# A change to a kernel

A Trainium2 kernel in Tile. Each change is traced through the code before it is run; then its result is given, and at the end why.

## The inputs

From the reference program:

~~~python
D_MODEL = 1024
BATCH = 1
SEQ = 1024
DEPTH = 1
HEAD_DIM = 64
SSM_WIDTH = 3 * D_MODEL // 8
FFT_WIDTH = D_MODEL // 4
ATT_WIDTH = D_MODEL - SSM_WIDTH - FFT_WIDTH
SSM_GROUP = 16
SSM_GROUPS = SSM_WIDTH // SSM_GROUP
SSM_STATE = 64
FFT_HEADS = FFT_WIDTH // HEAD_DIM
N_Q_HEADS = ATT_WIDTH // HEAD_DIM
N_KV_HEADS = 2
GQA_GROUP = N_Q_HEADS // N_KV_HEADS
KV_WIDTH = N_KV_HEADS * HEAD_DIM
IN_WIDTH = SSM_WIDTH + FFT_WIDTH + ATT_WIDTH + 2 * KV_WIDTH
WINDOW = 128
BLOCK = 128
KV_SPAN = 3 * BLOCK
D_FF = ((8 * D_MODEL // 3 + 255) // 256) * 256
DT_MIN = 1e-3
DT_MAX = 1e-1
RMS_EPS = 1e-6
NEG_INF = -1e30
N_ATT_HEADS = 8
ATT_HEAD_DIM = 64
ATT_WIDTH_2 = N_ATT_HEADS * ATT_HEAD_DIM
KV_LATENT = 128
IDX_HEADS = 4
IDX_DIM = 64
TOPK_MAX = 256
Q_BLOCK = 128
N_MLP_GROUPS = 8
MLP_GROUP_DIM = 64
MLP_WIDTH = N_MLP_GROUPS * MLP_GROUP_DIM
CHUNK = 128
MIX_WIDTH = ATT_WIDTH_2 + MLP_WIDTH
D_FF_2 = 2816
DEEPNORM_ALPHA = float((2 * DEPTH) ** 0.25)
LN_EPS = 1e-5
def setup_inputs(seed=0):
    out = dict(first_inputs(seed))
    for name, value in second_inputs(seed + 1).items():
        if name != "x":
            out[name + "_2"] = value
    return out
def setup_inputs(seed=0):
    import zlib
    import numpy as np
    out = dict(_drawn_inputs(seed))
    spreads = {}
    factors = {'lam_re': 6.665, 'kv_norm_g_2': 2.704}
    for name, (base, spread) in spreads.items():
        noise = np.random.default_rng([zlib.crc32(name.encode()), seed]).standard_normal(out[name].shape)
        drawn = base * np.exp(spread * noise) if base else spread * noise
        out[name] = __import__('jax').numpy.asarray(drawn.astype(out[name].dtype))
    for name, factor in factors.items():
        out[name] = (out[name] * factor).astype(out[name].dtype)
    return out
~~~

## The kernel

This version passes the check below. Parts that the changes do not touch are left out, as marked.

~~~python
from contextlib import ExitStack, contextmanager
from functools import partial
import numpy as np
import concourse.bass as bass
import concourse.tile as tile
from concourse import mybir
F32 = mybir.dt.float32
F32R = mybir.dt.float32r
I32 = mybir.dt.int32
AF = mybir.ActivationFunctionType
OP = mybir.AluOpType
AX = mybir.AxisListType.X
S = 1024
D = 1024
KT = 8
NF = 22
FF = 2816
ALPHA = float(2.0 ** 0.25)
LN_EPS = 1e-5
RMS_EPS = 1e-6
LAG = 2
TOPK_ORDER = [7, 3, 2, 6, 5, 4]
SPARSE_ORDER = [0, 1, 2, 3, 7, 4, 5, 6]
class Kern:
    def __init__(self, tc, A, C, out, ctx):
# ... lines 26 to 28 left out
        self.cst = ctx.enter_context(tc.tile_pool(name="cst", bufs=1))
        self.xt = ctx.enter_context(tc.tile_pool(name="xt", bufs=1))
        self.accp = ctx.enter_context(tc.tile_pool(name="accp", bufs=1))
        self.dram = ctx.enter_context(tc.tile_pool(name="dram", bufs=1, space=bass.MemoryType.DRAM))
        self.psA = ctx.enter_context(tc.tile_pool(name="psA", bufs=2, space=bass.MemoryType.PSUM))
        self.psB = ctx.enter_context(tc.tile_pool(name="psB", bufs=4, space=bass.MemoryType.PSUM))
        self.xh = self.xt.tile([128, KT, S], F32R, name="xh")
        self.xl = self.xt.tile([128, KT, S], F32R, name="xl")
        self.acc = self.accp.tile([128, 8, 1024], F32, name="acc")
        self.ident = self.cst.tile([128, 128], F32, name="ident")
        self.nc.sync.dma_start(out=self.ident, in_=C["ident"])
    @contextmanager
    def weights(self, raws, parts):
        with self.tc.tile_pool(name=f"wp{len(self.slots['raw'])}", bufs=1, reuse_waits="tile", side="right") as wp:
            had = {k: list(v) for k, v in self.slots.items()}
            for k, n in (("raw", raws), ("wh", parts), ("wl", parts)):
                self.slots[k] = [(wp, n)] * n + had[k]
            yield
            self.slots = had
    def slot(self, kind, shape, dt):
        s = self.slots[kind]
        s.append(s.pop(0))
        return s[-1][0].tile(list(shape), dt, name=kind, tag=kind, bufs=s[-1][1])
    def bankA(self, shape, dt=F32):
        return self.psA.tile(shape, dt, name="bA", tag="bA")
    def bankB(self, shape, dt=F32):
        return self.psB.tile(shape, dt, name="bB", tag="bB")
    def copy(self, out, in_, scale=None):
        if scale is None:
            self.nc.scalar.activation(out=out, in_=in_, func=AF.Copy)
        else:
            self.nc.scalar.activation(out=out, in_=in_, func=AF.Copy, scale=scale)
    def tt(self, out, a, b, op):
        self.nc.vector.tensor_tensor(out=out, in0=a, in1=b, op=op)
    def ts(self, out, a, s1, op0, s2=None, op1=None):
        if op1 is None:
            self.nc.vector.tensor_scalar(out=out, in0=a, scalar1=s1, scalar2=None, op0=op0)
        else:
            self.nc.vector.tensor_scalar(out=out, in0=a, scalar1=s1, scalar2=s2, op0=op0, op1=op1)
    def stt(self, out, a, s, b, op0, op1):
        self.nc.vector.scalar_tensor_tensor(out=out, in0=a, scalar=s, in1=b, op0=op0, op1=op1)
    def split(self, hi, lo, src):
        self.copy(hi, src)
        self.tt(lo, src, hi.bitcast(F32), OP.subtract)
    def mm3(self, out, wh, wl, xh, xl, start, stop):
        mm = self.nc.tensor.matmul
        mm(out, lhsT=wh, rhs=xh, start=start, stop=False)
        mm(out, lhsT=wh, rhs=xl, start=False, stop=False)
        mm(out, lhsT=wl, rhs=xh, start=False, stop=stop)
    def acc_tile(self, t, n=None):
        a = self.acc[:, t, :]
        return a if n is None else a.rearrange("p (n d) -> p n d", n=n)
    def raw(self, shape):
        return self.slot("raw", shape, F32)
    def load_cols(self, w, c0, n=256, eng=None):
        r = self.raw([128, KT, n])
        (eng or self.nc.sync).dma_start(out=r, in_=w[:, c0:c0 + n].rearrange("(k p) c -> p k c", p=128))
        return r
    def load_rows(self, w, r0, n=2):
        r = self.raw([128, n, 1024])
        self.nc.sync.dma_start(out=r, in_=w[r0:r0 + n * 128, :].rearrange("(k p) c -> p k c", p=128))
        return r
    def wsplit(self, src, shape):
        h, l = self.parts(shape)
        with self.tc.high_priority():
            self.split(h, l, src)
        return h, l
    def part(self, i, shape, dt=F32):
        return self.slot(("wh", "wl")[i], shape, dt)
    def parts(self, shape):
        return self.part(0, shape, F32R), self.part(1, shape, F32R)
    def rsqrt(self, pool, v, n, tag, y=None):
        if y is None:
            y = pool.tile([128, n], F32, name="rs_y", tag=tag + "y", bufs=2)
        t = pool.tile([128, n], F32, name="rs_t", tag=tag + "t", bufs=2)
        self.ts(t.bitcast(I32), v.bitcast(I32), 1, OP.logical_shift_right)
        self.ts(y.bitcast(I32), t.bitcast(I32), -1.0, OP.mult, float(0x5f3759df), OP.add)
        z = pool.tile([128, n], F32, name="rs_z", tag=tag + "z", bufs=2)
# ... lines 107 to 116 left out
    def down(self, gs, ws, first, after, tiles=range(8)):
# ... lines 118 to 135 left out
    def flush(self, t):
        while self.later and self.later[0][0] <= t:
            self.later.pop(0)[1]()
    def ffn(self, up, loads, w2, first, after, cut, early=None):
        def w2s(rd):
            return [self.wsplit(rd[:, j, :], [128, 1024]) for j in range(2)]
# ... lines 142 to 173 left out
    def gparts(self, pool):
        return (pool.tile([128, S], F32R, name="gh", tag="gh", bufs=3),
                pool.tile([128, S], F32R, name="gl", tag="gl", bufs=3))
    def hf(self, pool):
        return pool.tile([128, 2, 256], F32, name="hf", tag="hf", bufs=2)
    def t4(self, pool, bufs):
        return pool.tile([128, 1024], F32, name="t4", tag="t4", bufs=bufs)
    def swiglu(self, w1, w3, w2, ln, last, spill=None, early=None):
        tc, nc = self.tc, self.nc
        xh, xl = self.xh, self.xl
        with tc.tile_pool(name="ff", bufs=1, reuse_waits="tile") as pool:
# ... lines 185 to 208 left out
    def ln_rows(self, ln, scale=1.0):
        rows = self.raw([128, 2, 1024])
        for i in range(2):
            self.nc.gpsimd.dma_start(out=rows[:, i, :], in_=self.A[ln[i]].to_broadcast([128, 1024]))
        if scale != 1.0:
            self.copy(rows, rows, scale=scale)
        return rows[:, 0, :], rows[:, 1, :]
    def ln_apply(self, out, t, g, b, stats):
        z = self.acc[:, t, :]
        self.stt(out, z, stats[0][:, t, 0:1], g, OP.subtract, OP.mult)
        self.stt(out, out, stats[1][:, t:t + 1], b, OP.mult, OP.add)
    def ln_tail(self, pool, ln, eps, last, bufs=5):
        nc, acc = self.nc, self.acc
        gb = []
        mv = self.cst.tile([128, 8, 2], F32, name="mv", tag="mv", bufs=2)
        rstd = self.cst.tile([128, 8], F32, name="rstd", tag="rstd", bufs=2)
        self.stats = (mv, rstd)
        def after(t):
            st = pool.tile([128, 2, 6], F32, name="bst", tag="bst", bufs=2)
# ... lines 228 to 234 left out
            v = pool.tile([128, 2], F32, name="lnv", tag="lnv", bufs=2)
# ... lines 236 to 251 left out
    def vectors(self, parts, eng, pool):
        m = sum(k for _, k in parts)
        name = parts[0][0]
        cols = self.cst.tile([128, m], F32, name="cols_" + name)
        rows = pool.tile([m, 128], F32, name="rows_" + name)
# ... lines 257 to 264 left out
    def small_vectors(self):
        self.ones = self.cst.tile([128, 128], F32, name="ones")
        self.nc.vector.memset(self.ones, 1.0)
        self.col_at = {}
        self.vectors([("c", 8), ("g_pre_mix", 8), ("b_ada", 48)], self.nc.sync, self.cst)
    def col(self, name, k, n=1):
        return self.col_at[name][:, k:k + n]
    def mod_load(self, j, k, r, n=2, eng=None):
        (eng or self.nc.gpsimd).dma_start(out=r, in_=self.A["w_ada"][0, k * 128:(k + n) * 128, j * 1024:(j + 1) * 1024]
                               .rearrange("(k p) c -> p k c", p=128))
    def mod_add(self, a, r, k, eng=None):
        for i in range(r.shape[1]):
            cc = self.col("c", k + i)
            if eng:
                o = r[:, i, :] if k + i else a
                eng.tensor_tensor(out=o, in0=r[:, i, :], in1=cc.to_broadcast([128, 1024]), op=OP.mult)
                if k + i:
                    eng.tensor_tensor(out=a, in0=a, in1=o, op=OP.add)
            elif k + i == 0:
                self.ts(a, r[:, i, :], cc, OP.mult)
            else:
                self.stt(a, r[:, i, :], cc, a, OP.mult, OP.add)
    def mod_sum(self, j, out, a):
        ps = self.bankB([128, 8])
        for m in range(8):
            self.nc.tensor.matmul(ps[:, m:m + 1], lhsT=a[:, m * 128:(m + 1) * 128], rhs=self.ones[:, 0:1],
                                  start=True, stop=True)
        self.tt(out, ps, self.col("b_ada", 8 * j, 8), OP.add)
    def mod_steps(self, j, a, tile, eng=None, adder=None):
        for k in range(0, KT, 2):
            r = tile()
            self.mod_load(j, k, r, 2, eng or self.nc.sync)
            self.mod_add(a, r, k, adder)
            yield
    def mod_first(self, sh, sc, pool, room):
# ... lines 300 to 308 left out
        for k in range(0, 4, 2):
            r1.append(pool.tile([128, 2, 1024], F32, name="wa", tag="wa", bufs=2))
            self.mod_load(1, k, r1[-1])
        for k in range(4, KT):
            r1.append((room + [pool.tile([128, 1024], F32, name="wa7")])[k - 4][:, None, :])
# ... lines 314 to 317 left out
        cb = pool.tile([128, 8, 128], F32, name="modc")
# ... lines 319 to 339 left out
    def mod_row(self, g, gain, pool, name):
        self.tt(g, g, self.col(gain, 0, 8), OP.mult)
        ps = self.bankB([8, 128])
        self.nc.tensor.transpose(ps, g, self.ident)
        r = pool.tile([8, 128], F32, name="mrow", tag="mrow", bufs=2)
        self.copy(r, ps)
        d = self.dram.tile([1, 1024], F32, name=name)
        self.nc.gpsimd.dma_start(out=d.rearrange("o (r p) -> (o r) p", p=128), in_=r)
        return d
    def to_xt(self, xs, pair, xh, xl, pool, scale=None, bias=None, n=KT, at=0):
        nc = self.nc
        tk = slice(pair * 256, pair * 256 + 256)
# ... lines 352 to 366 left out
    def sumsq(self, out, x, junk):
        self.nc.scalar.activation(out=junk, in_=x, func=AF.Square, accum_out=out)
    def ssm_params(self, pool, tp):
        nc, A, tc = self.nc, self.A, self.tc
        tt, ts, stt = self.tt, self.ts, self.stt
        N = 24
        self.Bb = pool.tile([128, 2, N, 16], F32, name="Bb")
        self.PC = pool.tile([128, 2, N, 9], F32, name="PC")
        self.PB = pool.tile([128, 2, N, 8], F32, name="PB")
        self.Ta = pool.tile([128, 2, N, 16], F32, name="Ta")
        self.Tb = pool.tile([128, 2, N, 8], F32, name="Tb")
        self.rho = pool.tile([128, N], F32, name="rho")
        self.Ct = pool.tile([128, 3, 12, 16], F32, name="Ct")
        self.dsk = pool.tile([32, 12, 16], F32, name="dsk")
        n_t = [0]
        def tmp(dt=F32, shape=(128, N)):
            n_t[0] += 1
            return tp.tile(list(shape), dt, name=f"sp{n_t[0]}")
# ... lines 385 to 407 left out
        if True:
# ... lines 409 to 418 left out
            MAGIC = 12582912.0
# ... lines 420 to 476 left out
            PW = tmp(shape=(128, 2, N, 9))
# ... lines 478 to 482 left out
            def cmul(o, a, b, u, v):
                tt(u, a, b[0], OP.mult)
                tt(v, a[:, ::-1], b[1], OP.mult)
                tt(o[:, 0], u[:, 0], v[:, 0], OP.subtract)
                tt(o[:, 1], u[:, 1], v[:, 1], OP.add)
            def grow(T, at, m, b):
                cmul(T[:, :, :, at + m:at + 2 * m], T[:, :, :, at:at + m],
                     tuple(z[:, None, :, None].to_broadcast([128, 2, N, m]) for z in b), ub[:, :, :, :m],
                     vb[:, :, :, :m])
# ... lines 492 to 548 left out
    def ssm_input(self, b, ps, up):
        up = up.rearrange("p (s c) -> p s c", s=8)
        self.copy(up, ps.rearrange("p (c s) -> p s c", s=8)[:, ::-1, :])
        Ud = self.dram.tile([8, 16, 8, 128], F32, name=f"Ud{b}")
        self.nc.gpsimd.dma_start(out=Ud.rearrange("g c s k -> (g c) s k"), in_=up)
        return Ud
    def ssm(self, b, Ud, pool, yT):
        nc, tt = self.nc, self.tt
        q0, n0 = 4 * b, 8 * b
        n8 = slice(n0, n0 + 8)
        def T(shape, tag):
            return pool.tile(shape, F32, name=tag, tag=tag)
        cs, prep = T([128, 2, 8, 128], "cs"), T([128, 2, 8, 128], "RI")
        U, Tz = T([128, 8, 128], "U"), T([128, 8, 128], "T")
# ... lines 563 to 587 left out
        WC = T([128, 2, 2, 4, 9, 16], "WC")
        BD = Tz.rearrange("p a b -> p (a b)")[:, 0:512].rearrange("p (r n c) -> p r n c", r=2, n=8)
# ... lines 590 to 605 left out
        G = T([32, 4, 15, 16], "Gy")
# ... lines 607 to 622 left out
        Gd = self.dram.tile([4, 2, 16, 240], F32, name=f"Gd{b}")
# ... lines 624 to 627 left out
        RI = T([128, 2, 8, 128], "RI")
        R, I = RI[:, 0], RI[:, 1]
# ... lines 630 to 654 left out
        SS = T([128, 2, 8, 129], "WS")
# ... lines 656 to 701 left out
        def finish():
            self.tt(sg, sg, yT[m], OP.mult)
            self.split(ch[:, m, :], cl[:, m, :], sg)
        return finish
    def fft_weights(self, pool, tp):
        nc, C = self.nc, self.C
        self.cw = cw = pool.tile([128, 2, 2, 128], F32, name="cw")
        self.alt = pool.tile([128, 2], F32, name="alt")
        nc.gpsimd.dma_start(out=self.alt, in_=C["alt"])
        self.mid = pool.tile([128, 2, 2], F32, name="mid")
        nc.gpsimd.memset(cw, 0.0)
        wf = tp.tile([128, 2, 64], F32, name="wf")
        nc.gpsimd.dma_start(out=wf, in_=self.A["w_fft"][0].rearrange("(a h) d e -> (h d) a e", h=2))
        ph = tp.tile([128, 2, 128], F32, name="ph")
# ... lines 716 to 724 left out
        nc, C, tt = self.nc, self.C, self.tt
# ... lines 726 to 770 left out
    def stack(self, a, b, x):
        t, u = slice(0, 64), slice(64, 128)
        self.copy(a[t], x[t])
        self.copy(b[u], x[u])
        self.tt(a[u], x[t], a[t].bitcast(F32), OP.subtract)
        self.tt(b[t], x[u], b[u].bitcast(F32), OP.subtract)
    def window(self, qT, kz, v, ch, cl, pool, tile, glu, fill):
        nc, A, C = self.nc, self.A, self.C
        ba = pool.tile([128, 6, 384], F32, name="ba")
        nc.sync.dma_start(out=ba, in_=C["wbias"])
        sink = pool.tile([128, 6], F32, name="sink")
# ... lines 782 to 784 left out
        def scores(n, hs):
            kb = kbs[n]
            W = 128 * len(kb)
            off = (kb[0] - n + 1) * 128
            if n not in Ps:
                Ps[n] = tile()
                sts[n] = pool.tile([128, 5, 6], F32, name="st", tag="st", bufs=3)
            for h in hs:
# ... lines 793 to 796 left out
                nc.vector.tensor_tensor_reduce(out=Ps[n][:, h, :W], in0=ps[:, :W], in1=ba[:, h, off:off + W], scale=1.0,
                                               scalar=sink[:, h:h + 1], op0=OP.add, op1=OP.max,
                                               accum_out=sts[n][:, 0, h:h + 1])
        def offsets(n):
            st = sts[n]
            self.ts(st[:, 1, :], st[:, 0, :], -1.0, OP.mult)
            self.tt(st[:, 2, :], sink, st[:, 0, :], OP.subtract)
        def exps(n, hs):
            if n > 7:
                return
            P, st, W = Ps[n], sts[n], 128 * len(kbs[n])
            for h in hs:
                p = P[:, h, :W]
                nc.scalar.activation(out=p, in_=p, func=AF.Exp, bias=st[:, 1, h:h + 1], accum_out=st[:, 3, h:h + 1])
            if 5 in hs:
                nc.scalar.activation(out=st[:, 2, :], in_=st[:, 2, :], func=AF.Exp)
        def norm(n):
            P, st, W = Ps[n], sts[n], 128 * len(kbs[n])
            self.tt(st[:, 3, :], st[:, 3, :], st[:, 2, :], OP.add)
            nc.vector.reciprocal(out=st[:, 4, :], in_=st[:, 3, :])
            for h in range(6):
                p = P[:, h, :W]
                self.ts(p, p, st[:, 4, h:h + 1], OP.mult)
        scores(0, range(6))
        offsets(0)
# ... lines 822 to 828 left out
        for n in range(8):
# ... lines 830 to 832 left out
            def turn(i):
                if i >= len(kb):
                    return
                pt = self.bankA([128, 6, 128])
                for h in range(6):
                    nc.tensor.transpose(pt[:, h, :], P[:, h, i * 128:(i + 1) * 128], self.ident)
                PTs[i] = pool.tile([128, 6, 128], F32, name="PT", tag="PT", bufs=3)
                self.copy(PTs[i], pt)
            def out(i):
                if i >= len(kb):
                    return
                for kv in range(2):
                    r = slice(kv * 64, kv * 64 + 64)
                    nc.tensor.matmul(po[r].rearrange("p j q -> p (j q)"), lhsT=v[:, kb[i], r],
                                     rhs=PTs[i][:, 3 * kv:3 * kv + 3, :].rearrange("p j q -> p (j q)"),
                                     start=i == 0, stop=i == len(kb) - 1)
            def ahead(a):
                if N < 8:
                    scores(N, (a, a + 1))
# ... lines 852 to 873 left out
            self.copy(d, po)
            low = partial(self.tt, cl[:, 5:8, n * 128:(n + 1) * 128], po, d.bitcast(F32), OP.subtract)
        low()
    def proj(self, unit, xh, xl):
        h, l = unit
        ps = self.bankA([128, 2, 512])
        for half in range(2):
            c = slice(half * 512, half * 512 + 512)
            for k in range(KT):
                self.mm3(ps[:, half, :], h[:, k, :], l[:, k, :], xh[:, k, c], xl[:, k, c], k == 0, k == KT - 1)
        return ps
    def flat(self, ps):
        return ps.rearrange("p a n -> p (a n)")
    def first(self, gs, sh, pool, room):
# ... lines 888 to 895 left out
        def compute():
            next(mods)
            with self.tc.manual_schedule(engines={mybir.EngineType.DVE}):
                self.first_norm([self.acc_tile(t) for t in range(8)], pool, [self.bankA([128, 1024]) for _ in range(8)])
                next(mods)
                self.stt(gs, gs, 1.0, self.col("g_pre_mix", 0, 8), OP.add, OP.mult)
            for h in range(2):
                for k in range(0, KT, 2):
                    for p in (2 * h, 2 * h + 1):
                        self.to_xt([self.acc_tile(2 * p + t)[:, k * 128:] for t in range(2)], p, xh, xl, pool,
                                   gs[:, k:], sh[:, k:], 2, k)
        return compute
    def mixer1(self):
# ... lines 909 to 911 left out
        f8 = lambda name: cst.tile([128, 8], F32, name=name)
        gs, sh, self.gs_f, self.sh_f = f8("gs_m"), f8("sh_m"), f8("gs_f"), f8("sh_f")
        W = {}
        with tc.tile_pool(name="py", bufs=1, reuse_waits="tile") as py:
            yT = [py.tile([128, 1024], F32, name=f"yT{b}") for b in range(3)]
            with tc.tile_pool(name="fp", bufs=1, reuse_waits="tile") as fp:
                with tc.tile_pool(name="p1", bufs=1, reuse_waits="tile") as pp:
                    with tc.tile_pool(name="sp", bufs=1, reuse_waits="tile") as sp:
                        with tc.tile_pool(name="n1", bufs=1, reuse_waits="tile") as pool:
# ... lines 921 to 933 left out
                    def unit(r, j):
                        return self.flat(self.proj(self.wsplit(r[:, :, j * 128:(j + 1) * 128], [128, KT, 128]), xh, xl))
                    Ud = []
                    for b in range(3):
                        Ud.append(self.ssm_input(b, unit(wu[b // 2], b % 2), self.acc_tile(b)))
                    with tc.tile_pool(name="ssm", bufs=1, reuse_waits="tile") as pool:
                        for b in range(3):
# ... lines 941 to 970 left out
                with tc.tile_pool(name="att", bufs=1, reuse_waits="tile") as pool:
                    def probs():
                        return pool.tile([128, 6, 384], F32, name="P", tag="P", bufs=3)
                    def row_pair():
                        return probs().rearrange("p h k -> p (h k)")[:, :2048].rearrange("p (a c) -> p a c", a=2)
                    probs()
                    ma = [pool.tile([128, 1024], F32, name=f"ma{j}") for j in range(3)]
                    E = mybir.EngineType
                    def steps():
                        for j in range(2):
                            yield from self.mod_steps(2 + j, ma[j], row_pair, nc.sync)
                    gt = pool.tile([128, 8], F32, name="gt")
                    def fill():
                        for j, o in enumerate((gt, self.sh_f)):
                            self.mod_sum(2 + j, o, ma[j])
                            yield
                        r = self.out_rows((3, 4), self.raw([128, 2, 1024]))
                        for i, k in enumerate((3, 4)):
                            W[k] = self.wsplit(r[:, i, :], [128, 1024])
                            yield
                    mods = steps()
                    fills = fill()
                    with tc.manual_schedule(engines={E.DVE}):
                        for n in (6, 1, 1):
                            next(fft)
                            for _ in range(n):
                                next(mods)
                    for _ in self.mod_steps(4, ma[2], lambda: self.raw([128, 2, 1024]), adder=nc.gpsimd):
                        pass
                    wg = pool.tile([128, 3, 384], F32, name="wg")
                    nc.sync.dma_start(out=wg, in_=A["w_glu"][0].rearrange("(k p) c -> p k c", p=128))
                    with tc.manual_schedule(engines={E.DVE, E.PE, E.Activation}):
                        self.window(qT, kz, v, ch, cl, pool, probs, partial(self.ssm_glu, yT, ch, cl, wg), fills)
                    self.mod_sum(4, self.gs_f, ma[2])
# ... lines 1005 to 1007 left out
    def first_norm(self, xs, pool, junk=None):
        ss = pool.tile([128, len(xs)], F32, name="ss", tag="ss", bufs=2)
        for i, x in enumerate(xs):
            self.sumsq(ss[:, i:i + 1], x, junk[i] if junk else self.t4(pool, 2))
        self.ts(ss, ss, 1.0 / D, OP.mult, RMS_EPS, OP.add)
        r = self.rsqrt(pool, ss, len(xs), "fn")
        for i, x in enumerate(xs):
            if junk:
                self.copy(x, x, scale=r[:, i:i + 1])
            else:
                self.ts(x, x, r[:, i:i + 1], OP.mult)
    def residual(self, y, gt, x, out, pool, tag, bufs=5, scratch=None):
        ss = pool.tile([128, 1], F32, name="rss", tag=tag + "s", bufs=2)
        if scratch is None:
            scratch = junk = self.t4(pool, bufs)
        else:
            junk = y
        self.sumsq(ss, y, scratch)
        self.ts(ss, ss, 1.0 / D, OP.mult, RMS_EPS, OP.add)
        r = self.rsqrt(pool, ss, 1, tag)
        self.stt(junk, y, r[:, 0:1], gt, OP.mult, OP.mult)
        self.tt(out, junk, x, OP.add)
    def out_rows(self, ks, r):
        w = self.A["w_out"][0]
        for i, k in enumerate(ks):
            if k < 5:
                self.nc.sync.dma_start(out=r[:, i, :], in_=w[k * 128:(k + 1) * 128, :])
            else:
                for a in range(2):
                    r0 = 640 + 64 * (k - 5 + 3 * a)
                    self.nc.sync.dma_start(out=r[a * 64:a * 64 + 64, i, :], in_=w[r0:r0 + 64, :])
        return r
    def mixer1_out(self, W):
        tc, nc, A = self.tc, self.nc, self.A
        ch, cl = self.xh, self.xl
        self.x1d = self.dram.tile([S, D], F32, name="x1d")
        order = (3, 4, 5, 6, 7, 0, 1, 2)
        with tc.tile_pool(name="wo", bufs=1, reuse_waits="tile") as pool:
            for n in range(2, KT, 2):
                ks = order[n:n + 2]
                r = self.out_rows(ks, self.raw([128, 2, 1024]))
                for i, k in enumerate(ks):
# ... lines 1050 to 1052 left out
                    W[k] = (pool.tile([128, 1024], F32R, name=f"oh{k}"), pool.tile([128, 1024], F32R, name=f"ol{k}"))
                    self.split(*W[k], r[:, i, :])
            gt = pool.tile([128, 1024], F32, name="gtr")
            nc.gpsimd.dma_start(out=gt, in_=self.gt_row.to_broadcast([128, 1024]))
            xs = []
            for t in range(8):
                x = self.acc_tile(t)
                nc.gpsimd.dma_start(out=x, in_=A["x"][0, t * 128:(t + 1) * 128, :])
                tk = slice(t * 128, (t + 1) * 128)
                ps = self.bankA([128, 2, 512])
                for half in range(2):
                    c = slice(half * 512, half * 512 + 512)
                    for i, k in enumerate(order):
                        h, l = W[k]
                        nc.tensor.matmul(ps[:, half, :], lhsT=ch[:, k, tk], rhs=h[:, c], start=i == 0, stop=False)
                        nc.tensor.matmul(ps[:, half, :], lhsT=ch[:, k, tk], rhs=l[:, c], start=False, stop=False)
                        nc.tensor.matmul(ps[:, half, :], lhsT=cl[:, k, tk], rhs=h[:, c], start=False, stop=i == 7)
                self.residual(self.flat(ps), gt, x, x, pool, "r1", 2)
                nc.gpsimd.dma_start(out=self.x1d[tk, :], in_=x)
                xs.append(x)
                if t % 2:
                    self.first_norm(xs[t - 1:t + 1], pool)
                    self.later.append((t + LAG, lambda t=t: self.to_xt(xs[t - 1:t + 1], t // 2, ch, cl, pool, self.gs_f,
                                                                       self.sh_f)))
                self.flush(t)
            self.flush(99)
    def ffn1(self):
# ... lines 1080 to 1082 left out
        with tc.tile_pool(name="ffc", bufs=1, reuse_waits="tile") as pool:
            cw = pool.tile([128, 176], F32, name="cw")
            rows = pool.tile([88, 2, 128], F32, name="cwr")
# ... lines 1086 to 1093 left out
            def conv(u, ps, j, a, e):
                nc.scalar.activation(out=u[:, a:e], in_=ps[:, a:e], func=AF.Identity, scale=cw[:, 44 + j:45 + j],
                                     bias=cw[:, 132 + j:133 + j])
                b = max(a, 1)
                self.stt(u[:, b:e], ps[:, b - 1:e - 1], cw[:, j:j + 1], u[:, b:e], OP.mult, OP.add)
                self.stt(u[:, b - 1:e - 1], ps[:, b:e], cw[:, 88 + j:89 + j], u[:, b - 1:e - 1], OP.mult, OP.add)
            def up(f, rg, rv):
# ... lines 1101 to 1103 left out
                def mm(i, half):
                    c = slice(half * 512, half * 512 + 512)
                    h, l = us[i]
                    for k in range(KT):
                        self.mm3(ps[i][:, half, :], h[:, k, :], l[:, k, :], xh[:, k, c], xl[:, k, c], k == 0,
                                 k == KT - 1)
                def glu(a, e):
                    g, v = uv
                    nc.scalar.activation(out=g[:, a:e], in_=g[:, a:e], func=AF.Gelu_apprx_tanh)
                    self.tt(g[:, a:e], g[:, a:e], v[:, a:e], OP.mult)
                    self.split(gh[:, a:e], gl[:, a:e], g[:, a:e])
                def begin():
                    us.extend(self.wsplit(r[:, :, j:j + 128], [128, KT, 128]) for r in (rg, rv))
                def whole():
# ... lines 1118 to 1122 left out
                    for i, c in enumerate((f, NF + f)):
                        if f:
                            ps.append(self.bankA([128, 2, 512]))
                            mm(i, 0)
                        mm(i, 1)
                        uv.append(self.t4(pool, 5))
                        conv(uv[i], self.flat(ps[i]), c, 0, 1024)
                    glu(0, 1024)
                def one():
                    begin()
                    for i, c in enumerate((f, NF + f)):
                        ps.append(self.bankA([128, 2, 512]))
                        mm(i, 0)
                        uv.append(self.t4(pool, 5))
                        conv(uv[i], self.flat(ps[i]), c, 0, 512)
                    glu(0, 384)
                def two():
                    for i, c in enumerate((f, NF + f)):
                        mm(i, 1)
                        conv(uv[i], self.flat(ps[i]), c, 512, 1024)
                    glu(384, 1024)
# ... lines 1144 to 1146 left out
            def early(f):
                if f == 0:
                    ma.append(pool.tile([128, 1024], F32, name="ma"))
                    for _ in self.mod_steps(5, ma[0], lambda: self.raw([128, 2, 1024])):
                        pass
                elif f == 8:
                    g = pool.tile([128, 8], F32, name="gt")
                    self.mod_sum(5, g, ma[0])
                    self.gt_row = self.mod_row(g, "g_post_ffn", pool, "gt_f")
            gt = []
            scr = pool.tile([128, 1024], mybir.dt.bfloat16, name="scr")
            def tail(t):
                if t == 0:
                    gt.append(self.raw([128, 1024]))
                    nc.gpsimd.dma_start(out=gt[0], in_=self.gt_row.to_broadcast([128, 1024]))
                x = self.t4(pool, 5)
                nc.gpsimd.dma_start(out=x, in_=self.x1d[t * 128:(t + 1) * 128, :])
                self.residual(acc[:, t, :], gt[0], x, x, pool, "r2", scratch=scr)
                self.copy(acc[:, t, :], x, scale=2.0 * ALPHA)
                pair.append(x)
                if t % 2:
                    xs = pair[-2:]
                    self.later.append((t + LAG, lambda: self.to_xt(xs, t // 2, xh, xl, pool)))
            self.ffn(up, lambda f: (self.load_cols(wu, f * 128), self.load_cols(wu, FF + f * 128)), A["w_down"][0],
                     True, tail, 3, early)
    def mixer2(self):
# ... lines 1173 to 1175 left out
        tt, ts, stt, copy = self.tt, self.ts, self.stt, self.copy
# ... lines 1177 to 1182 left out
        E = mybir.EngineType
        with tc.tile_pool(name="p2", bufs=1, reuse_waits="tile") as p2:
            cc = self.raw([128, 2048])
            cn, cT = cc[:, :1024].rearrange("p (t c) -> p t c", t=8), cc[:, 1024:]
            uk, uv = cc[:, :512], cc[:, 512:1024]
            wi = p2.tile([128, 8, 4], F32, name="wi")
            with tc.tile_pool(name="p3", bufs=1, reuse_waits="tile") as p3, \
                    tc.manual_schedule(engines={E.PE, E.DVE, E.Activation}):
                sc = p3.tile([128, n], F32, name="sc")
                caus = p3.tile([128, 3, 128], F32, name="caus")
                nc.gpsimd.dma_start(out=caus, in_=C["caus"])
                junk = p3.tile([128, 1024], mybir.dt.bfloat16, name="junk")
                c0 = p3.tile([128, 6], F32, name="c0")
                kvg = p2.tile([128, 128], F32, name="kvg")
                nc.gpsimd.dma_start(out=kvg, in_=A["kv_norm_g_2"].to_broadcast([128, 128]))
                def cut(r):
                    return self.wsplit(r, [128, KT, 128])
                def proj(u):
                    return self.flat(self.proj(u, xh, xl))
                def turned(x):
                    ps = self.bankA([128, 8, 128])
                    for t in range(8):
                        tp(ps[:, t, :], x[:, t * 128:(t + 1) * 128], ident)
                    return ps
                def count(b, out, v, op):
                    nc.vector.tensor_scalar(out=junk[:, :(b + 1) * 128], in0=sc[:, off[b]:off[b] + (b + 1) * 128],
                                            scalar1=v, scalar2=None, op0=op, op1=OP.add, accum_out=out)
                r = self.load_cols(w, 896, 68)
                h, l = self.parts([128, KT, 128])
# ... lines 1212 to 1223 left out
                for i in range(2):
                    tt(kl[i * 64:i * 64 + 64], kd, kh[0:64].bitcast(F32), OP.subtract)
                iq = p3.tile([128, 4, 1024], F32R, name="iq", tag="q")
                u1 = cut(r[:, :, 128:256])
# ... lines 1228 to 1235 left out
                def index(b, hd):
                    W = (b + 1) * 128
                    s = sc[:, off[b]:off[b] + W]
                    ps = self.products(iq[:, hd, b * 128:(b + 1) * 128], hd % 2, kh, kl, W)
                    rl = p3.tile([128, 1024], F32, name="rl", tag="rl", bufs=2)
                    nc.scalar.activation(out=rl[:, :W].rearrange("p (a n) -> p a n", a=1 + (W > 512)), in_=ps,
                                         func=AF.Relu, scale=0.125)
                    if hd == 0:
                        ts(s, rl[:, :W], wi[:, b, 0:1], OP.mult)
# ... lines 1245 to 1250 left out
                def latent():
# ... lines 1252 to 1263 left out
                    sq = p3.tile([128, 1024], F32, name="sq", tag="rl", bufs=2).rearrange("p (t c) -> p t c", t=8)
                    nc.gpsimd.tensor_tensor(out=sq, in0=cn, in1=cn, op=OP.mult)
                    yield
                    ss = p2.tile([128, 8], F32, name="css")
# ... lines 1268 to 1280 left out
                def zload(q):
                    zr[q] = self.load_cols(w, 964 + 256 * q, 256)
                    zw[q] = []
                def zcut(q):
                    i = len(zw[q])
                    zw[q].append(self.wsplit(zr[q][:, 4 * i:4 * i + 4, :], [128, 4, 256]))
                def zt(q, t):
                    tk = slice(t * 128, (t + 1) * 128)
                    ps = self.bankB([128, 256])
                    for k in range(KT):
                        hh, ll = (x[:, k % 4, :] for x in zw[q][k // 4])
                        self.mm3(ps, xh[:, k, tk], xl[:, k, tk], hh, ll, k == 0, k == KT - 1)
                    nc.scalar.activation(out=acc[:, t, q * 256:(q + 1) * 256], in_=ps, func=AF.Gelu_apprx_tanh)
                zload(2)
                lat = latent()
                S = [(b, hd) for hh in (0, 2) for b in (7, 6, 5, 4, 3, 2) for hd in (hh, hh + 1)]
# ... lines 1297 to 1309 left out
                gb = p3.tile([128, 1024], F32, name="ggb", tag="rl", bufs=2)
# ... lines 1311 to 1316 left out
                Q = []
                qr, qu = {}, {}
                def qload(i):
                    qr[i] = self.load_cols(w, 256 * i, 256)
                def qcut(j):
                    qu[j] = cut(qr[j // 2][:, :, j % 2 * 128:j % 2 * 128 + 128])
                def queries(j):
                    if not Q:
                        Q.append(p3.tile([128, 4, 1024], F32, name="Q", tag="q"))
# ... lines 1326 to 1336 left out
                def do(f, *a):
                    steps.append(partial(f, *a))
                def chunk(f, *a):
                    do(f, *a)
                    steps.append(None)
                order = [(2, t) for t in range(2, 8)] + [(q, t) for q in (3, 0, 1) for t in range(8)]
                nxt = {2: 3, 3: 0, 0: 1}
# ... lines 1344 to 1369 left out
                PACE = 0.78
# ... lines 1371 to 1384 left out
                def keys(j):
                    ps = self.bankA([128, 2, 512])
                    for a in range(2):
                        mm(ps[:, a, :], lhsT=uk[:, j * 128:(j + 1) * 128], rhs=cT[:, a * 512:a * 512 + 512],
                           start=True, stop=True)
                    ab = self.parts([128, 1024])
                    self.stack(*ab, self.flat(ps))
                    K.extend(ab)
                def values(m):
                    ps = self.bankB([128, 512])
                    mm(ps, lhsT=cT[:, m * 128:(m + 1) * 128], rhs=uv, start=True, stop=True)
                    copy(v[m], ps)
# ... lines 1397 to 1406 left out
    def products(self, q, odd, kh, kl, W):
        mm = self.nc.tensor.matmul
        ps = self.bankA([128, 2, 512])
        r = slice(odd * 64, odd * 64 + 64)
        n = 1 + (W > 512)
        L = W // n
        for a in range(n):
            k = slice(a * L, a * L + L)
            mm(ps[:, a, :L], lhsT=q, rhs=kh[:, k], start=True, stop=False)
            mm(ps[:, a, :L], lhsT=q[r], rhs=kl[r, k], start=False, stop=True)
        return ps[:, :n, :L]
    def topk(self, sc, off, caus, c0, count, pool):
        nc = self.nc
        tt, ts, stt = self.tt, self.ts, self.stt
        B = TOPK_ORDER
# ... lines 1422 to 1424 left out
        nt = pool.tile([128, 18], F32, name="nt")
        nc.gpsimd.dma_start(out=nt, in_=self.C["nt511"])
        n = [0]
        def sm(m=6, dt=F32):
            n[0] += 1
            return pool.tile([128, m], dt, name=f"tk{n[0]}")
        junk2 = pool.tile([128, 1024], mybir.dt.bfloat16, name="junk2")
# ... lines 1432 to 1436 left out
        def flip(i, b):
            if i < 3:
                ts(sl[b], sl[b], sg[:, i:i + 1], OP.mult)
            else:
                self.copy(sl[b], sl[b], scale=sg[:, i:i + 1])
            tt(dg[b], dg[b], keep, OP.min)
# ... lines 1443 to 1449 left out
        for bit in range(30, -1, -1):
            ts(cand, v, 1 << bit, OP.bitwise_or)
            for i, b in enumerate(B):
# ... lines 1453 to 1455 left out
                else:
                    nc.scalar.activation(out=junk2[:, :(b + 1) * 128], in_=sl[b], func=AF.Sign, scale=-1.0, bias=cf,
                                         accum_out=ct[:, i:i + 1])
            yield
            tt(ok, ct, lim, OP.is_le)
# ... lines 1461 to 1463 left out
        for g in range(2):
# ... lines 1465 to 1481 left out
            for i, b in reversed(list(enumerate(gB))):
                W = (b + 1) * 128
# ... lines 1484 to 1486 left out
                e = pool.tile([128, 1024], F32, name="tke", tag="rl", bufs=2)
                cum = pool.tile([128, 1024], F32, name="tkc", tag="rl", bufs=2)
# ... lines 1489 to 1492 left out
                stt(sl[b], sl[b], vf[:, i:i + 1], e[:, :W], OP.is_gt, OP.add)
                nc.scalar.activation(out=sl[b], in_=sl[b], func=AF.Copy, scale=1e30, bias=-1e30)
                yield
        yield
    def gmlp(self, pool, wr, gb):
        nc, A, C, acc = self.nc, self.A, self.C, self.acc
        wx = pool.tile([128, 10, 128], F32, name="wx", tag="q")
# ... lines 1500 to 1509 left out
        bs = pool.tile([128, 8], F32, name="bs")
# ... lines 1511 to 1513 left out
        mv = pool.tile([128, 8, 2], F32, name="gmv")
        v = pool.tile([128, 8], F32, name="gv")
        yield
        for t in range(8):
            st = pool.tile([128, 6], F32, name="gst", tag="gst", bufs=2)
            nc.vector.bn_stats(out=st, in_=acc[:, t, 512:])
            nc.vector.bn_aggr(out=mv[:, t, :], in_=st)
            if t == 3:
                yield
# ... lines 1523 to 1525 left out
        for t in range(8):
            x = acc[:, t, 512:]
            self.ts(x, x, mv[:, t, 0:1], OP.subtract, r[:, t:t + 1], OP.mult)
            nc.gpsimd.tensor_tensor(out=x, in0=x, in1=g, op=OP.mult)
            nc.gpsimd.tensor_tensor(out=x, in0=x, in1=b, op=OP.add)
# ... lines 1531 to 1542 left out
    def sparse(self, sc, off, caus, Q, K, v, fill, room, pool):
        nc, xh, xl, copy = self.nc, self.xh, self.xl, self.copy
        mm = nc.tensor.matmul
        U = [(b, j) for b in SPARSE_ORDER for j in range(4)]
        half = (slice(0, 64), slice(64, 128))
        ql, sts, rcs, pos = {}, {}, {}, {}
        def prep(b, hh):
            js, tk = slice(2 * hh, 2 * hh + 2), slice(b * 128, (b + 1) * 128)
            ql[b, hh] = l = pool.tile([128, 2, 128], F32R, name="ql", tag="ql", bufs=2)
            for x, r in zip((xh[:, js, tk], xl[:, js, tk]), half):
                for d in half:
                    nc.vector.tensor_copy(out=x[d], in_=Q[r, js, tk])
                self.tt(l[r], Q[r, js, tk], x[r].bitcast(F32), OP.subtract)
        def score(u, o):
            if u >= len(U):
                return
            b, j = U[u]
            hd = 2 * j + o
            W = (b + 1) * 128
            n = 1 + (W > 512)
            L = W // n
            r = half[o]
            if not o:
                sts[u] = pool.tile([128, 4, 2], F32, name="sst", tag="sst", bufs=5)
            st = sts[u][:, :, o:o + 1]
            ps = self.bankA([128, 2, 512])
            for a in range(n):
                k = slice(a * L, a * L + L)
                mm(ps[:, a, :L], lhsT=(xh, xl)[o][:, j, b * 128:(b + 1) * 128], rhs=K[hd][:, k], start=True, stop=False)
                mm(ps[:, a, :L], lhsT=ql[b, j // 2][r, j % 2, :], rhs=K[hd][r, k], start=False, stop=True)
            if b < 2:
                bias = caus[:, 1 - b:2, :].rearrange("p a b -> p (a b)")
            else:
                bias = sc[:, off[b]:off[b] + W]
            p = self.acc_tile(hd)[:, :W]
            nc.vector.tensor_tensor_reduce(out=p.rearrange("p (a n) -> p a n", a=n), in0=ps[:, :n, :L],
                                           in1=bias.rearrange("p (a n) -> p a n", a=n), scale=1.0, scalar=-3.0e38,
                                           op0=OP.add, op1=OP.max, accum_out=st[:, 0])
            self.ts(st[:, 1], st[:, 0], -1.0, OP.mult)
            nc.scalar.activation(out=p, in_=p, func=AF.Exp, bias=st[:, 1], accum_out=st[:, 2])
        def sums(u):
            if u >= len(U):
                return
            st = sts[u]
            nc.vector.reciprocal(out=st[:, 3, :], in_=st[:, 2, :])
            rcs[u] = pool.tile([128, 2, 64], F32, name="rc", tag="rc", bufs=5)
            nc.gpsimd.tensor_copy(out=rcs[u], in_=st[:, 3, :, None].to_broadcast([128, 2, 64]))
        steps = [(u, m) for u, (b, j) in enumerate(U) for m in range(0, b + 1, 2)]
        PT = room.rearrange("p (s i o q) -> p s i o q", s=4, i=2, o=2)
        def turn(s):
            if s >= len(steps):
                return
            u, m = steps[s]
            b, j = U[u]
            n = min(2, b + 1 - m)
            pt = self.bankB([128, 2, 2, 128])
            for i in range(n):
                for o in range(2):
                    nc.tensor.transpose(pt[:, i, o, :], self.acc_tile(2 * j + o)[:, (m + i) * 128:(m + i + 1) * 128],
                                        self.ident)
            d = PT[:, s % 4, :n]
            if s % 4 == 3:
                nc.vector.tensor_copy(out=d, in_=pt[:, :n])
            else:
                copy(d, pt[:, :n])
        def out(s):
            u, m = steps[s]
            b, j = U[u]
            if not m:
                pos[u] = self.bankB([128, 512])
            for i in range(min(2, b + 1 - m)):
                for o in range(2):
                    hd = 2 * j + o
                    mm(pos[u][half[o], :128], lhsT=v[m + i][:, hd * 64:hd * 64 + 64], rhs=PT[:, s % 4, i, o, :],
                       start=m + i == 0, stop=m + i == b)
        def finish(u):
            b, j = U[u]
            tk = slice(b * 128, (b + 1) * 128)
            po = pos[u]
            nc.tensor.transpose(po[:, 128:256], rcs[u].rearrange("p v d -> p (v d)"), self.ident)
            rb = pool.tile([128, 128], F32, name="rb", tag="rb", bufs=2)
            nc.vector.tensor_copy(out=rb, in_=po[:, 128:256])
            self.tt(rb, po[:, :128], rb, OP.mult)
            copy(xh[:, j, tk], rb)
            self.tt(xl[:, j, tk], rb, xh[:, j, tk].bitcast(F32), OP.subtract)
        prep(SPARSE_ORDER[0], 0)
        prep(SPARSE_ORDER[0], 1)
        yield
        for u in range(3):
            for o in range(2):
                score(u, o)
            sums(u)
        turn(0)
        turn(1)
        for s, (u, m) in enumerate(steps):
            b, j = U[u]
            if not m and j % 2 == 0 and u + 4 < len(U):
                nb, nj = U[u + 4]
                prep(nb, nj // 2)
            if not m:
                score(u + 3, 0)
            turn(s + 2)
            if m == b // 4 * 2:
                score(u + 3, 1)
                sums(u + 3)
            out(s)
            if m + 2 > b:
                finish(u)
                if u % 4 == 1:
                    next(fill, None)
    def mixer2_out(self):
# ... lines 1654 to 1656 left out
        for _ in range(1):
            self.slots['raw'].append(self.slots['raw'].pop(0))
        with tc.tile_pool(name="wo2", bufs=1, reuse_waits="tile") as pool:
            W = []
            for k in range(0, KT, 2):
                r = self.load_rows(w, k * 128)
                for i in range(2):
                    if k + i < 4:
                        W.append(self.wsplit(r[:, i, :], [128, 1024]))
                    else:
                        h = pool.tile([128, 1024], F32R, name=f"oh{k + i}")
                        l = pool.tile([128, 1024], F32R, name=f"ol{k + i}")
                        self.split(h, l, r[:, i, :])
                        W.append((h, l))
            stats = self.stats
            g1, b1 = self.ln_rows(("ln1_g_2", "ln1_b_2"), ALPHA)
            tail = self.ln_tail(pool, ("ln2_g_2", "ln2_b_2"), LN_EPS, False, 4)
            for t in range(8):
                tk = slice(t * 128, (t + 1) * 128)
                nc.sync.dma_start(out=acc[:, t, :], in_=self.x2d[tk, :])
                ps = self.bankA([128, 2, 512])
                for half in range(2):
                    c = slice(half * 512, half * 512 + 512)
                    for k in range(KT):
                        h, l = W[k]
                        nc.tensor.matmul(ps[:, half, :], lhsT=xh[:, k, tk], rhs=h[:, c], start=k == 0, stop=False)
                        nc.tensor.matmul(ps[:, half, :], lhsT=xh[:, k, tk], rhs=l[:, c], start=False, stop=False)
                        nc.tensor.matmul(ps[:, half, :], lhsT=xl[:, k, tk], rhs=h[:, c], start=False, stop=k == 7)
                z = acc[:, t, :]
                self.ln_apply(z, t, g1, b1, stats)
# ... lines 1687 to 1690 left out
    def run(self):
        with self.weights(2, 2):
            W = self.mixer1()
            with self.weights(1, 2):
                self.mixer1_out(W)
                self.rest()
    def rest(self):
        A = self.A
        self.ffn1()
        self.x2d = self.dram.tile([S, D], F32, name="x2d")
# ... lines 1701 to 1704 left out
        def early(f):
            if f:
                return
            g, b = self.ln_rows(("ln2_g_2", "ln2_b_2"), 2.0 * ALPHA)
            for t in range(8):
                self.ln_apply(self.acc[:, t, :], t, g, b, stats)
        self.swiglu(A["ffn2_w1_2"][0], A["ffn2_w3_2"][0], A["ffn2_w2_2"][0], ("ln3_g_2", "ln3_b_2"), True,
                    early=early)
def constants():
# ... lines 1714 to 1722 left out
    alt = np.tile((-1.0) ** np.arange(128)[:, None], (1, 2))
# ... lines 1724 to 1732 left out
    return {
        "caus": caus,
        "nt511": np.concatenate([last + q - 510, np.tile(np.repeat([[-1, -2]], 3), (128, 1)),
                                 np.tile(last + 128 + [0, 0, 0, 1, 1, 1], (128, 1))], 1).astype(f),
        "tri": (kk[:, None] <= kk[None, :]).astype(f),
        "ident": np.eye(128, dtype=f),
        "m16": np.tile(np.eye(16, dtype=f), (2, 1)),
# ... lines 1740 to 1743 left out
_INS = [
# ... lines 1745 to 1750 left out
def kernel(**inputs):
# ... lines 1752 to 1756 left out
    A = {n: nc.dram_tensor("in_" + n, a.shape, F32, kind="ExternalInput").ap() for n, a in arrays.items()}
    C = {n: nc.dram_tensor("const_" + n, a.shape, F32, kind="ExternalInput").ap() for n, a in consts.items()}
    out = nc.dram_tensor("out", (1, S, D), F32, kind="ExternalOutput").ap()
# ... lines 1760 to 1767 left out
~~~

## The check

Each version is built for the chip and then run in the instruction-level simulator with its race detector on. The run must end, and the outputs must be finite and agree with the reference within bounds. A version can fail by a data race, a semaphore race, a deadlock, NaN or inf, wrong values, a read of memory that it has not written, or a refusal by the build. The simulator fills memory that was never written with NaN and refuses most reads of bytes that still belong to an earlier tile. Tile gives a tile its slot at its first write; tiles of one tag take their slots in the order in which the code first writes them, while other ready work may be reordered; a deadlock over slots is found when the kernel is built. The race detector takes semaphore waits and drains, with what follows from them, as order. Queue order serves between TensorE's matmuls and transposes, except in the row-tile case below; on another engine it does not order a compute instruction's write after an earlier compute instruction's read, whatever the distance. It also counts as data races, when nothing orders them, two engines on one PSUM bank and 32-partition quadrant, reads included; two matmuls from different row tiles of one tiling mode into one bank and quadrant; and two Pool instructions in which different Q7 cores both read or both write the same 16 partitions, the cores being counted from each operand's start partition. A wait on an engine's compute instruction covers its earlier compute instructions. Most reads of SBUF or PSUM bytes last written under another tensor's name are refused, padding included.

## Change 1, to the kernel above

~~~diff
--- before.py
+++ after.py
@@ -1187,7 +1187,7 @@
             uk, uv = cc[:, :512], cc[:, 512:1024]
             wi = p2.tile([128, 8, 4], F32, name="wi")
             with tc.tile_pool(name="p3", bufs=1, reuse_waits="tile") as p3, \
-                    tc.manual_schedule(engines={E.PE, E.DVE, E.Activation}):
+                    tc.manual_schedule(engines={E.PE, E.DVE, E.Activation, E.Pool}):
                 sc = p3.tile([128, n], F32, name="sc")
                 caus = p3.tile([128, 3, 128], F32, name="caus")
                 nc.gpsimd.dma_start(out=caus, in_=C["caus"])
@@ -1551,8 +1551,8 @@
             ql[b, hh] = l = pool.tile([128, 2, 128], F32R, name="ql", tag="ql", bufs=2)
             for x, r in zip((xh[:, js, tk], xl[:, js, tk]), half):
                 for d in half:
-                    nc.vector.tensor_copy(out=x[d], in_=Q[r, js, tk])
-                self.tt(l[r], Q[r, js, tk], x[r].bitcast(F32), OP.subtract)
+                    nc.gpsimd.tensor_copy(out=x[d], in_=Q[r, js, tk])
+                nc.gpsimd.tensor_tensor(out=l[r], in0=Q[r, js, tk], in1=x[r].bitcast(F32), op=OP.subtract)
         def score(u, o):
             if u >= len(U):
                 return
@@ -1579,10 +1579,10 @@
                                            in1=bias.rearrange("p (a n) -> p a n", a=n), scale=1.0, scalar=-3.0e38,
                                            op0=OP.add, op1=OP.max, accum_out=st[:, 0])
             self.ts(st[:, 1], st[:, 0], -1.0, OP.mult)
-            nc.scalar.activation(out=p, in_=p, func=AF.Exp, bias=st[:, 1], accum_out=st[:, 2])
+            late.append(lambda: nc.scalar.activation(out=p, in_=p, func=AF.Exp, bias=st[:, 1], accum_out=st[:, 2]))
+            if o:
+                late.append(lambda: sums(u))
         def sums(u):
-            if u >= len(U):
-                return
             st = sts[u]
             nc.vector.reciprocal(out=st[:, 3, :], in_=st[:, 2, :])
             rcs[u] = pool.tile([128, 2, 64], F32, name="rc", tag="rc", bufs=5)
@@ -1625,13 +1625,18 @@
             self.tt(rb, po[:, :128], rb, OP.mult)
             copy(xh[:, j, tk], rb)
             self.tt(xl[:, j, tk], rb, xh[:, j, tk].bitcast(F32), OP.subtract)
+        late = []
+        def due():
+            for f in late:
+                f()
+            late.clear()
         prep(SPARSE_ORDER[0], 0)
         prep(SPARSE_ORDER[0], 1)
         yield
         for u in range(3):
             for o in range(2):
                 score(u, o)
-            sums(u)
+            due()
         turn(0)
         turn(1)
         for s, (u, m) in enumerate(steps):
@@ -1639,12 +1644,12 @@
             if not m and j % 2 == 0 and u + 4 < len(U):
                 nb, nj = U[u + 4]
                 prep(nb, nj // 2)
+            due()
             if not m:
                 score(u + 3, 0)
             turn(s + 2)
             if m == b // 4 * 2:
                 score(u + 3, 1)
-                sums(u + 3)
             out(s)
             if m + 2 > b:
                 finish(u)
~~~

### Trace

1. The hunks in order:
- `manual_schedule` in `mixer2` gains `E.Pool`, so Pool keeps program order inside the p3 block.
- `prep` moves four copies and two subtracts from DVE to Pool. It reads `Q` and writes `xh`, `xl` and tag `ql` (bufs=2).
- `score` defers its Exp into `late`, and at `o == 1` defers `sums(u)` too. This touches `acc`, `sst` (bufs=5) and `rc` (bufs=5). The range guard in `sums` goes.
- `late` and `due()` are added, and the prologue calls `due()` once per unit.
- The loop calls `due()` after `prep` and before `score(u + 3, 0)`. The direct `sums(u + 3)` is gone.

2. Do the closures bind the right values? `p`, `st` and `u` are locals of one `score` call, and none is rebound after the append. The loop variable `a` is not captured. `late` is assigned before the first `score`. Each call therefore keeps its own tile views, and this closes.

3. Is Exp still traced before `turn` reads `acc`?
- The prologue runs score(0,0), score(0,1), then `due()`, giving Exp, Exp, sums(0). Units 1 and 2 follow the same way.
- For b=0, units 0 to 3 have one step each. Step 0 scores unit 3 and does turn(2), whose unit 2 is done. Step 1 calls `due()`, which emits both Exps and sums(3), then does turn(3). The Exps come first.
- For b=7, the steps are m=0,2,4,6. Score(u+3,0) is at m=0, its Exp at the `due()` of m=2, score(u+3,1) at m=2, and its Exp and sums at m=4. The first turn of u+3 is two steps before that unit begins, inside u+2.
- At the end, unit 31 is scored during unit 28 and its work is flushed one step later. For u+3 >= 32, `score` returns before appending, so the removed guard is not missed.
All trips close.

4. Do the `sst` and `rc` slots still suffice? score(u+3,0) takes the slot of unit u-2, whose last readers in `sums(u-2)` were traced several units earlier. rc[u+3] is written at the step after scoring and reuses rc[u-2], whose transpose in `finish(u-2)` is already traced. No program-order cycle arises. The same holds for `ql`: `prep` for unit u+4 (j even) reuses the slot of ql[b, j//2], read by the scores of units u and u+1. Score(u+1) was issued at unit u-2. This closes.

5. Are the new Pool operands legal? `Q` is p3 SBUF, `xh`/`xl` are SBUF and `ql` is SBUF. No PSUM operand appears, which is what the Trainium skill (PSUM page) forbids for GpSimd. Shapes are [64, 2, 128] on each side. The subtract reads `Q[r]` and `x[r]` from the same start partition. Whether Pool rounds to F32R as DVE does is not stated by the Trainium skill, so no fault is drawn from it.

6. Could the Pool program order deadlock? The visible Pool users are the `caus`, `kvg` and `nt511` DMAs, `sq`, the `gmlp` multiplies and adds, the copies and subtracts of `prep` and the `rc` copies. Each waits on work traced before it. The bodies of `latent`, `topk` and `gmlp` are partly left out, so nothing further is claimed.

7. Which Q7 cores do the new instructions use? Counting from each operand's start:
- `out=x[d], in_=Q[r]` with r=0:64 and d=0:64: cores 0-3 read partitions 0-63 and write 0-63.
- r=0:64 and d=64:128: core 0 reads 0-15 and writes 64-79.
- r=64:128 and d=0:64: core 0 reads 64-79 and writes 0-15.
- r=d=64:128: core 0 reads and writes 64-79.
- The second-half subtract: core 0 reads and writes 64-79.
Within one `prep`, partitions 64-79 always belong to core 0, so the six agree with one another. The read of `x[r]` after its write is on the same core.

8. Do they agree with the neighbouring Pool work? `nc.gpsimd.tensor_copy(out=rcs[u], in_=st[:, 3, :, None]...)` has 128 partitions starting at 0, so core 4 reads and writes partitions 64-79. Against `prep`, core 0 and core 4 both write 64-79 and both read 64-79. The bytes differ, but the check's rule names the 16 partitions, reads included, and so asks only whether something orders the pair.

9. Is there an order? Take unit 2, step s=2, with b=0 and j=2:
- `u + 4 = 6` gives `prep(1, 1)`, six Pool instructions.
- `due()` then emits the Exps of unit 4 and sums(4). The rc[4] copy follows on Pool.
- rc[4] is the fifth tile of a tag with five slots, so it has no slot release to wait for. Its wait is on DVE's `reciprocal` of unit 4, which follows the Exp of unit 4.
- Unit 4 is b=1, j=0 and uses ql[1,0] and `xh`/`xl` of j=0 from `prep(1, 0)`. Nothing there needs `prep(1, 1)`. Its first consumer is score(6), traced at unit 3, after this copy.
- No printed DVE instruction between waits on `prep(1, 1)`.
The copy's waits thus cover `prep(1, 0)` but not `prep(1, 1)`. Queue order does not help: the Trainium skill (GPSIMD page) says consecutive Pool instructions are no barrier between Q7 cores, and a core starts the next once its own share is done. Core 4 has no share in the 64-partition instructions and can run the copy while core 0 is still on partitions 64-79.

10. Did the old code have this pair? There `prep` was on DVE and the printed Pool work of `sparse` was only the full 128-partition `rc` copy, with core k on partitions 16k always. The pair is new. It recurs at later units with even j: `prep` of unit u+4, then sums(u+2).

11. Weighing: the deferral, slots and shapes close, and values would be the same numbers. The fault that stands is the Pool pair of step 9, with different cores on partitions 64-127 and no wait between. What could spare it is a wait placed by Tile between such Pool instructions, or a detector that asks for shared bytes. The printed lines show neither. The forecast is a data race.

Verdict before the run: it fails with a data race (chance of passing: 30 in 100).

### Result

The version passed the check.

## Why change 1 passed

A near version produced NaN or inf:

~~~text
NonfiniteError: bst_16683 has 508 nonfinite elements, 33.07291666666667%
~~~

From that version to this one:

~~~diff
--- before.py
+++ after.py
@@ -1645,8 +1645,8 @@
                 nb, nj = U[u + 4]
                 prep(nb, nj // 2)
+            due()
             if not m:
                 score(u + 3, 0)
             turn(s + 2)
-            due()
             if m == b // 4 * 2:
                 score(u + 3, 1)
~~~

The easiest place to break was the order between a deferred Exp and the transpose that reads the same `acc` tile. `turn(s + 2)` reads `self.acc_tile(2 * j + o)`, and the Exp works in place on that tile. For b = 0 and b = 1 every unit is one step, so s = u.

The Exp of `score(3, 1)` is appended at s = 0, and `turn(3)` is traced at s = 1. Here `due()` stands before `turn(s + 2)`, so both Exps of unit 3 come first. In the near version `due()` followed `turn(s + 2)` but preceded `score(u + 3, 1)`. The o = 0 Exp was emitted in time, while the o = 1 Exp was still in `late` when `turn(3)` read its tile. That transpose took raw masked scores. The code's data flow decides this: a read gets the value of the last write traced before it.

The message fits. `bst` holds 128 × 2 × 6 = 1536 elements, and 508 is 33.07%. 508 is also 127 × 4: likely the rows with a masked key, times two halves and two nonfinite fields each. Masked values near 1e30 would overflow when `bn_stats` squares them. The message does not name the Exp, and the lines building `caus` are not printed.

The trace in hindsight. Step 9 went wrong. It said "No printed DVE instruction between waits on `prep(1, 1)`" and took that as no order between `prep(1, 1)` and the `rc[4]` copy. It reasoned from data dependencies alone, although Tile generates every semaphore and its waits are not in the printed code. Step 11 admitted that a wait placed by Tile could spare the pair, yet still forecast a race.

The run reported no race. Which wait or detector condition spares the pair is not shown, and a simulator pass does not settle it for the chip. The core counts in steps 7 and 8 hold: core 0 and core 4 both touch partitions 64-79.

Step 3 traced the decisive order correctly, `due()` then `turn(3)`, but the last step did not rank it as the riskiest place. Moving `due()` three lines down, past `turn(s + 2)`, tried on units 3 to 7, would have shown how narrow the margin is. The slot counts of step 4 recount correctly. Step 10 was too general: `prep` of unit u+4 is followed by sums(u+2) only where the unit before u has one step, so up to unit 8. From unit 10 on, `late` is empty when an even-j unit begins, and the next `rc` copy is that of sums(u+3), at a later step of unit u.

To carry over. When an in-place operation is deferred into a list, trace the shortest units and check that the flush is written before the first read of that tile. Where Tile writes the semaphores, a missing data dependency leaves a suspected Pool pair open rather than proving a race.
